# A change to a kernel

A Trainium2 kernel in raw Bass. Each change is traced through the code before it is run; then its result is given, and at the end why.

## The inputs

From the reference program:

~~~python
D_MODEL = 1024
BATCH = 1
SEQ = 256
DEPTH = 2
CHUNK = 64
N_META = 16
N_MIXERS = 2
EPS = 1e-6
GLA_HEADS = 4
GLA_KEY = D_MODEL // 2
GLA_DK = GLA_KEY // GLA_HEADS
GLA_DV = D_MODEL // GLA_HEADS
GLA_GATE_RANK = 16
GLA_TAU = 16.0
GLA_IN = 2 * GLA_KEY + 2 * D_MODEL
ATT_HEADS = 8
ATT_HEAD_DIM = D_MODEL // ATT_HEADS
KV_LATENT = 256
IDX_HEADS = 8
IDX_DIM = 64
TOPK_MAX = 256
Q_BLOCK = 128
DSA_IN = ATT_HEADS * ATT_HEAD_DIM + KV_LATENT + IDX_HEADS * IDX_DIM + IDX_DIM + IDX_HEADS
REL_BUCKETS = 32
REL_MAX_DIST = 128
D_FF = -(-(8 * D_MODEL) // (3 * 256)) * 256
N_GLA = (DEPTH + 1) // 2
N_DSA = DEPTH // 2
N_A = DEPTH // 2
N_B = DEPTH - N_A
LEFT_CHUNKS = 8
BAND = (LEFT_CHUNKS + 1) * CHUNK
PAD = LEFT_CHUNKS * CHUNK
D_RNN = D_MODEL
LRU_BLOCKS = 8
LRU_BW = D_RNN // LRU_BLOCKS
CONV_W = 4
LRU_C = 8.0
N_HEADS = 16
HEAD_DIM = D_MODEL // N_HEADS
MAX_REL = 2 * CHUNK
MIN_REL = -(CHUNK - 1)
NREL = MAX_REL - MIN_REL + 1
D_FF_2 = 4 * D_MODEL
def setup_inputs(seed=0):
    out = dict(first_inputs(seed))
    for name, value in second_inputs(seed + 1).items():
        if name != "x":
            out[name + "_2"] = value
    return out
def setup_inputs(seed=0):
    import zlib
    import numpy as np
    out = dict(_drawn_inputs(seed))
    spreads = {}
    factors = {'dsa_g_kv': 3.384,
     'a_b_gate_2': 8.0,
     'kv_norm_2': 4.582,
     'k_norm_2': 8.0,
     'b_norm_2': 8.0,
     'b_q_norm_2': 8.0,
     'b_rel_bias_2': 7.367}
    for name, (base, spread) in spreads.items():
        noise = np.random.default_rng([zlib.crc32(name.encode()), seed]).standard_normal(out[name].shape)
        drawn = base * np.exp(spread * noise) if base else spread * noise
        out[name] = __import__('jax').numpy.asarray(drawn.astype(out[name].dtype))
    for name, factor in factors.items():
        out[name] = (out[name] * factor).astype(out[name].dtype)
    return out
~~~

## The kernel

This version passes the check below. Parts that the changes do not touch are left out, as marked.

~~~python
from contextlib import ExitStack
import concourse.bass as bass
import numpy as np
from concourse import mybir
F32 = mybir.dt.float32
F32R = mybir.dt.float32r
BF16 = mybir.dt.bfloat16
ALU = mybir.AluOpType
ACT = mybir.ActivationFunctionType
AX = mybir.AxisListType
P = 128
D = 1024
KD = D // P
META = 16
SEQ = 256
# ... lines 16 to 28 left out
HEADS2, HD2 = 16, 64
# ... lines 30 to 34 left out
STEPS_AFTER_VALUES = [0, 2, 2, 2, 3, 2, 3, 2]
# ... lines 36 to 78 left out
C_ID, C_GSEL, C_HSEL, C_PAIR, C_GBRD = 0, 128, 160, 288, 290
# ... lines 80 to 105 left out
def skewed_biases(rel_bias, rel2):
# ... lines 107 to 109 left out
    bias2 = rel2[:, ::-1][:, at].transpose(1, 0, 2).copy()
# ... lines 111 to 119 left out
def build(nc, hT, weights, cols, w_a2, bias1_rows, bias2_rows, constants, outT):
    ctx = ExitStack()
    with ctx:
# ... lines 123 to 154 left out
        ident = con[:, C_ID:C_ID + P]
# ... lines 156 to 176 left out
        S = get("S", [P, 2, GLA_HEADS, GLA_DV])
# ... lines 178 to 217 left out
        at_pad = get("at_pad", [P, 40])
        at_hi = get("at_hi", [P, ATT_HEADS, SEQ], F32R)
        at_lo = get("at_lo", [P, ATT_HEADS, SEQ], F32R)
        stack.close()
        stack, get = region()
        gate2 = get("gate2", [P, KD, SEQ])
        rec = get("rec", [P, KD, SEQ + 3])
        xc = get("xc", [P, KD, SEQ])
        cv = get("cv", [P, 2, 2, SEQ])
        gsig = get("gsig", [P, KD, 2 * SEQ])
        a_s = get("a_s", [P, KD, SEQ])
        t_s = get("t_s", [P, KD, SEQ])
        b_s = get("b_s", [P, KD, SEQ])
        gelu_s = gate2
        lr_pad = get("lr_pad", [P, 40])
        lr_hi = get("lr_hi", [P, KD, SEQ], F32R)
        lr_lo = get("lr_lo", [P, KD, SEQ], F32R)
        stack.close()
        stack, get = region()
        y_s = get("y_s", [P, 2, SEQ])
        y2_s = get("y2_s", [P, 2, SEQ])
        m_hi = get("m_hi", [P, FF2T, SEQ], F32R)
        m_lo = get("m_lo", [P, FF2T, SEQ], F32R)
        stack.close()
        stack, get = region()
        xq_hi = get("xq_hi", [P, KD, SEQ], F32R)
        xq_lo = get("xq_lo", [P, KD, SEQ], F32R)
        k2 = get("k2", [P, KD, SEQ])
        v2 = get("v2", [P, 2, D])
        q2 = get("q2", [P, KD, SEQ])
        sq2 = get("sq2", [P, 4, SEQ])
        sq2_hi = get("sq2_hi", [P, 4, SEQ], F32R)
        sq2_lo = get("sq2_lo", [P, 4, SEQ], F32R)
        hsel = get("hsel", [P, P], F32R)
        hbrd = get("hbrd", [HEADS2, D], F32R)
        rstd_tok = get("rstd_tok", [P, 2])
        k2std = get("k2std", [HEADS2, SEQ])
        k2rs = get("k2rs", [HEADS2, SEQ])
        k2rs_hi = get("k2rs_hi", [HEADS2, SEQ], F32R)
        k2rs_lo = get("k2rs_lo", [HEADS2, SEQ], F32R)
        q2std = get("q2std", [HEADS2, 2, SEQ])
        q2rs = get("q2rs", [P, 2, 2 * HEADS2])
        gkq = get("gkq", [P, 1])
        bias2 = get("bias2", [P, HEADS2, SEQ])
        lg2 = get("lg2", [P, 2, 2, SEQ])
        pe2 = get("pe2", [P, 2, 2, SEQ])
        pn2 = get("pn2", [P, 2, 2, SEQ])
        pt2 = get("pt2", [P, 2, 2 * SEQ])
        nmx2 = get("nmx2", [P, 2 * HEADS2])
        rs2 = get("rs2", [P, 2 * HEADS2])
        ri2 = get("ri2", [P, 2 * HEADS2])
        o2_hi, o2_lo = xq_hi, xq_lo
        stack.close()
        def bank(name):
            return ctx.enter_context(nc.psum_tensor(name, [P, 512], F32))
        acc = [bank(f"acc{b}") for b in range(4)]
        stat = bank("stat")
        pa = [bank("pa0"), bank("pa1")]
        pt = bank("pt")
        spread_bank = [pa[0], pt, acc[2], acc[3]]
# ... lines 278 to 283 stand in the diff
        hi_ready = sem("hi_ready")
        lo_ready = sem("lo_ready")
        units_used = sem("units_used")
        acc_free = sem("acc_free")
        h_loaded = [sem(f"h_loaded{n}") for n in range(4)]
        in_loaded = sem("in_loaded")
        setup = sem("setup")
        sq_ready = sem("sq_ready")
        sq_added = sem("sq_added")
        xhi_ready = sem("xhi_ready")
        x_ready = sem("x_ready")
        stat_ready = sem("stat_ready")
        std_ready = sem("std_ready")
        rstd_ready = sem("rstd_ready")
        dve_own = sem("dve_own")
        sems = {}
        def s_(name):
            if name not in sems:
                sems[name] = sem(name)
            return sems[name]
        own = [0]
        def own_wait(dve, ins):
            own[0] += 1
            ins.then_inc(dve_own, 1)
            dve.wait_ge(dve_own, own[0])
        def col(name, n=0):
            return par[:, COLS[name] + n:COLS[name] + n + 1]
        def dcol(name, n):
            return par[:, bass.ds(n + COLS[name], 1)]
        def tile_read(phase, n=0):
            return n + (MT[phase] + 1)
        NORMS = ["mix0", "ffn0", "mix1", "ffn1", "final", "mlp0", "att2", "mlp1"]
        NORM = {n: k for k, n in enumerate(NORMS)}
        XN = {"mix0": 0, "ffn0": 1, "mix1": 2, "ffn1": 3, "lru": 4, "mlp0": 5, "att2": 6, "mlp1": 7}
        block = ctx.enter_context(nc.Block())
        @block.sync
        def _(sp):
            sp.dma_start(par[:, :], cols).then_inc(s_("par_loaded"), 16)
            sp.dma_start(w_raw[:, 0, 0:HALF], weights[0, :, 0:HALF]).then_inc(s_("first_raw"), 16)
            for quarter in range(4):
                n = slice(2 * quarter, 2 * quarter + 2)
                sp.dma_start(h[:, n, :], hT[:, n, :]).then_inc(h_loaded[quarter], 16)
                if quarter == 0:
                    sp.dma_start(w_raw[:, 0, HALF:], weights[0, :, HALF:]).then_inc(raw_loaded[0], 16)
            for u in range(1, RING):
                sp.dma_start(w_raw[:, u, :], weights[u, :, :]).then_inc(raw_loaded[u], 16)
            sp.dma_start(a2[:, :], w_a2).then_inc(in_loaded, 16)
            sp.dma_start(con[:, :], constants).then_inc(in_loaded, 16)
            def reload_rings(first, stop):
                with sp.Fori(first, stop) as i:
                    for s in range(RING):
                        sp.wait_ge(lo_ready, i * RING + (s + 1 - RING))
                        sp.dma_start(w_raw[:, s, :], weights[bass.ds(i * RING + s, 1), :, :]
                                     .rearrange("a p n -> p (a n)")).then_inc(raw_loaded[s], 16)
            gate_units = [FIRST["lru_in"] + e for e, item in enumerate(LRU_IN) if item[0] == "g"]
            ring_a, ring_b = (gate_units[0] + RING) // RING, (gate_units[1] + RING) // RING + 1
            reload_rings(1, ring_a)
            for u in range(ring_a * RING, ring_b * RING):
                if u - RING in gate_units:
                    sp.wait_ge(units_used, u + 1 - RING)
# ... lines 344 to 356 left out
        def _(pool):
# ... lines 358 to 421 left out
            for k in range(HEADS2):
# ... lines 423 to 427 left out
                pool.tensor_tensor(pn2[:, k % 2, :, 0:n], pe2[:, k % 2, :, 0:n], scale, ALU.mult)\
# ... lines 429 to 431 left out
        def _(act):
            def split_hi(u, slot, turns):
# ... lines 434 to 436 left out
                nc.scalar.copy(w_hi[:, slot, :], w_raw[:, slot, :]).then_inc(hi_ready, 1)
# ... lines 438 to 470 left out
            nc.scalar.copy(spl[:, 0:1], eps[:, 0:1]).then_inc(s_("act_awake"), 1)
            act.wait_ge(s_("first_raw"), 16)
            nc.scalar.copy(w_hi[:, 0, 0:HALF], w_raw[:, 0, 0:HALF]).then_inc(s_("first_hi"), 1)
            act.wait_ge(s_("par_loaded"), 16)
            act.wait_ge(setup, 5)
            for n in range(KD):
                act.wait_ge(h_loaded[n // 2], 16)
                make_x("norm_mix0", n, allt)
                if n == 1:
                    act.wait_ge(raw_loaded[0], 16)
                    nc.scalar.copy(w_hi[:, 0, HALF:], w_raw[:, 0, HALF:]).then_inc(hi_ready, 1)
# ... lines 482 to 528 left out
            def lead_gated(n):
                act.wait_ge(s_("gated"), n + 1)
                nc.scalar.copy(ga_hi[:, n, allt], o_T[:, n, :]).then_inc(s_("ga_hi_ready"), 1)
# ... lines 532 to 541 left out
            def gated_mlp(layer, tok):
# ... lines 543 to 557 left out
                def lead(n, p):
                    act.wait_ge(s_("mid_ready"), n + (base + 1))
                    nc.scalar.copy(mid_hi[:, bass.ds(n, 1), 0:tok.stop - tok.start], mid_s[:, p:p + 1, tok])\
# ... lines 561 to 590 left out
            for n in range(2):
                act.wait_ge(s_("cn_ready"), n + 1)
                nc.scalar.copy(c_hi[:, n, :], c_T[:, n, :]).then_inc(s_("chi_ready"), 1)
# ... lines 594 to 604 left out
            for i in range(8):
# ... lines 606 to 611 left out
                nc.scalar.copy(kh[:, i, :], acc[i % 4][:, 0:T]).then_inc(s_("kh_copied"), 1)
# ... lines 613 to 615 left out
            for g in range(6):
# ... lines 617 to 626 left out
                nc.scalar.copy(vh[0:n, b, k * 512:(k + 1) * 512], acc[g % 4][0:n, :]).then_inc(s_("vh_copied"), 1)
            nc.scalar.copy(ident_r[:, :], ident).then_inc(s_("ident_r_ready"), 1)
            for m in range(2):
                ahead("dsa_q2nd", m)
            for t in range(2 * ATT_HEADS + 4):
                if 2 <= t < 2 * ATT_HEADS + 2:
# ... lines 633 to 637 left out
                    nc.scalar.copy(pt1[:, k % 2, 0:n], trans1[k % 2][:, 0:n]).then_inc(s_("pt1_ready"), 1)
# ... lines 639 to 648 left out
                if t >= 4 and t % 2 == 0:
                    hd = t // 2 - 2
                    act.wait_ge(s_("pv1"), 2 * hd + 2)
                    nc.scalar.copy(at_hi[:, hd, :], acc[hd % 4][:, 0:SEQ]).then_inc(s_("at_hi_ready"), 1)
# ... lines 653 to 701 left out
            def lead_out(n):
                act.wait_ge(s_("lru_mid"), n + 1)
                nc.scalar.copy(lr_hi[:, n, :], b_s[:, n, :]).then_inc(s_("lr_hi_ready"), 1)
# ... lines 705 to 758 left out
            def relu_mlp(layer, norm):
                base = FF2T * layer
                ph = f"mlp{layer}_in"
                def lead(n, j):
                    act.wait_ge(s_("y2_ready"), n + (base + 1))
                    nc.scalar.copy(m_hi[:, bass.ds(n, 1), :], y2_s[:, j % 2:j % 2 + 1, :])\
                        .then_inc(s_("m_hi_ready"), 1)
                def step(i, j):
                    ahead(ph, j, 4, i)
                    if j or not isinstance(i, int):
                        lead(4 * i + (j - 1), j - 1)
                    else:
                        root(norm, xt)
                    act.wait_ge(acc_free, tile_read(ph, 4 * i + j))
                    nc.scalar.activation(y2_s[:, j % 2, :], y_s[:, j % 2, :], ACT.Square).then_inc(s_("y2_ready"), 1)
                for j in range(4):
                    step(0, j)
                with act.Fori(1, FF2T // 4) as i:
                    for j in range(4):
                        step(i, j)
                lead(FF2T - 1, 3)
            relu_mlp(0, "mlp0")
            residual("mlp0_out", 4, "kv_norm", xt, xs_hi)
            def square2(i, src):
                if i >= 4:
                    act.wait_ge(s_("sq2_added"), i - 3)
                nc.scalar.activation(sq2[:, i % 4, :], src, ACT.Square).then_inc(s_("sq2_ready"), 1)
                if i >= LATE_SQUARES:
                    return
                act.wait_ge(s_("sq2_ready"), i + 1)
                nc.scalar.copy(sq2_hi[:, i % 4, :], sq2[:, i % 4, :]).then_inc(s_("sq2_hi_ready"), 1)
            for m in range(KD):
                ahead("k2", m)
                if m == 0:
                    root("att2", xt)
                nc.scalar.activation(xq_hi[:, m, :], h[:, m, xt], ACT.Copy, scale=col("b_norm", m))\
                    .then_inc(s_("xq_hi_ready"), 1)
                act.wait_ge(acc_free, tile_read("k2", m))
                square2(m, k2[:, m, :])
                if m == 0:
                    nc.scalar.copy(hsel[:, :], con[:, C_HSEL:C_HSEL + P]).then_inc(s_("hsel_ready"), 1)
                if m == 5:
                    nc.scalar.copy(hbrd[:, :], con[0:HEADS2, C_HBRD:C_HBRD + D]).then_inc(s_("hbrd_ready"), 1)
            def query_root(half):
                act.wait_ge(s_("q2ss_ready"), half + 1)
                nc.scalar.activation(q2std[:, half, :], query_bank[half][0:HEADS2, 0:SEQ], ACT.Sqrt,
                                     bias=eps[0:HEADS2, 1:2]).then_inc(s_("q2std_ready"), 1)
            def query_unit(m):
                ahead("q2", m)
                if m == 1:
                    act.wait_ge(s_("k2rs_ready"), 1)
                    nc.scalar.copy(k2rs_hi[:, :], k2rs[:, :]).then_inc(s_("k2rs_hi_ready"), 1)
                if m == 6:
                    query_root(0)
                act.wait_ge(acc_free, tile_read("q2", m))
                square2(KD + m, q2[:, m, :])
                if m == 0:
                    act.wait_ge(s_("k2ss_ready"), 1)
                    nc.scalar.activation(k2std[:, :], stat[0:HEADS2, 0:SEQ], ACT.Sqrt, bias=eps[0:HEADS2, 0:1],
                                         scale=1.0 / HD2).then_inc(s_("k2std_ready"), 1)
            def attention_step(t, cast=None):
                if 3 <= t < HEADS2 + 3:
                    k = t - 3
                    act.wait_ge(s_("ptr2"), k + 1)
# ... lines 823 to 829 stand in the diff
                    n = SEQ if t % 2 else P
                    act.wait_ge(s_("max2"), t + 1)
                    if t >= 2:
                        act.wait_ge(s_("norm2"), t - 1)
                    for g in range(2):
                        ins = nc.scalar.activation(pe2[:, t % 2, g, 0:n], lg2[:, t % 2, g, 0:n], ACT.Exp,
                                                   bias=nmx2[:, 2 * t + g:2 * t + g + 1],
                                                   accum_out=rs2[:, 2 * t + g:2 * t + g + 1])
                    ins.then_inc(s_("exp2"), 1)
                if t >= 5 and t % 2:
                    m = (t - 5) // 2
                    act.wait_ge(s_("pv2"), 2 * m + 2)
                    nc.scalar.copy(o2_hi[:, m, :], acc[2 + m % 2][:, 0:SEQ]).then_inc(s_("o2_hi_ready"), 1)
            def evict_values(k):
                dims = slice(k // 2 * SEQ, (k // 2 + 1) * SEQ)
                act.wait_ge(units_used, FIRST["v2"] + k + 1)
                act.wait_ge(s_("rstd_turned"), 1)
                for b in range(2):
                    nc.scalar.activation(v2[:, b, dims], acc[0][:, b * SEQ:(b + 1) * SEQ], ACT.Copy,
                                         scale=rstd_tok[:, b:b + 1]).then_inc(s_("v2_copied"), 1)
            t = 0
            for m in range(KD):
                query_unit(m)
            for k in range(KD):
                if k == 1:
                    query_root(1)
                if k == 0:
                    ahead("v2", 0)
                if k % 2:
                    evict_values(k)
                for i in range(STEPS_AFTER_VALUES[k]):
                    attention_step(t, k if i == 1 else None)
                    t += 1
            for t in range(t, HEADS2 + 5):
                attention_step(t)
            residual("o2", 1, "mlp_norm1", xt, xs_hi)
            relu_mlp(1, "mlp1")
            for k in range(4 * KD):
                ahead("mlp1_out", k)
        @block.tensor
        def _(pe):
            def unit(u, slot, out, xh, xl, tok, first, last, ntiles=TILES, k0=0, gate=None):
                pe.wait_ge(lo_ready, u + 1)
                for n in range(ntiles):
                    if gate is not None:
                        pe.wait_ge(gate[0], gate[1] + k0 + n + 1)
                    wh = w_hi[:, slot, n * P:(n + 1) * P]
                    wl = w_lo[:, slot, n * P:(n + 1) * P]
                    k = k0 + n
                    nc.tensor.matmul(out, wh, xh[:, k, tok], start=first and n == 0, stop=False)
                    nc.tensor.matmul(out, wh, xl[:, k, tok], start=False, stop=False)
                    ins = nc.tensor.matmul(out, wl, xh[:, k, tok], start=False, stop=last and n == ntiles - 1)
                return ins.then_inc(units_used, 1)
            def four(phase, k, mt, stride, i, xh, xl, tok, gate=None, kunits=1, ktail=TILES, norm=None, norm_at=0):
                n = tok.stop - tok.start
                for j in range(4):
                    m = mt + j + (4 * i if stride else 0)
                    if not (isinstance(m, int) and m < 4):
                        pe.wait_ge(acc_free, m - 3)
# ... lines 889 to 909 left out
            def keep_warm(out, count):
                for _ in range(count):
                    nc.tensor.matmul(out[:, 0:P], ones[:, :], ones[:, :], start=True, stop=True)
            keep_warm(pt, WARM_UP)
# ... lines 914 to 955 left out
            def to_tokens(i):
                lo, hi = TOKEN_TILES[i]
                for part, (src, first, out) in enumerate([(v_T, 0, pa[0]), (k_T, 0, pt), (v_T, 4, stat)]):
# ... lines 959 to 964 left out
                    for g in range(4):
                        ins = nc.tensor.transpose(out[0:hi - lo, g * P:(g + 1) * P], src[:, first + g, lo:hi], ident)
# ... lines 967 to 1071 left out
            for qt in range(2):
                ins = nc.tensor.transpose(pt[:, qt * IDX_HEADS:(qt + 1) * IDX_HEADS],
# ... lines 1074 to 1158 left out
            def transpose1(t):
# ... lines 1160 to 1168 left out
                for b0 in key_blocks(t):
                    ins = nc.tensor.transpose(trans1[t % 2][:, b0:b0 + P], pn1[:, t % 2, b0:b0 + P], ident)
# ... lines 1171 to 1296 left out
            def head_squares(i):
                m = i % KD
                out, start, stop = (stat, 0, KD - 1) if i < KD else (pt, 0, 3) if m < 4 else (stat, 4, KD - 1)
                sel = hsel[:, 16 * m:16 * m + 16]
                if i >= LATE_SQUARES:
                    pe.wait_ge(s_("sq2_ready"), i + 1)
                    nc.tensor.matmul(out[0:HEADS2, 0:SEQ], con[:, C_HSEL + 16 * m:C_HSEL + 16 * m + 16], sq2[:, i % 4, :],
# ... lines 1304 to 1308 left out
                nc.tensor.matmul(out[0:HEADS2, 0:SEQ], sel, sq2_hi[:, i % 4, :], start=m == start, stop=False)
                nc.tensor.matmul(out[0:HEADS2, 0:SEQ], sel, sq2_lo[:, i % 4, :], start=False, stop=m == stop)                    .then_inc(s_("sq2_added"), 1)
            def spread_key_scale(m):
                if m >= 2:
                    pe.wait_ge(s_("k2n_ready"), m - 1)
                sel = hbrd[:, P * m:P * (m + 1)]
                if m == 0:
                    pe.wait_ge(s_("hbrd_ready"), 1)
                nc.tensor.matmul(pa[m % 2][:, 0:SEQ], sel, k2rs_hi[:, :], start=True, stop=False)
                nc.tensor.matmul(pa[m % 2][:, 0:SEQ], sel, k2rs_lo[:, :], start=False, stop=True)\
                    .then_inc(s_("k2rs_spread"), 1)
            for m in range(KD):
                u = FIRST["k2"] + m
                pe.wait_ge(acc_free, MT["k2"] + m - 3)
                unit(u, u % RING, acc[m % 4][:, 0:SEQ], xs_hi, xs_lo, xt, True, True,
                     gate=(x_ready, 8 * XN["att2"]) if m == 0 else None)
                if m == 0:
                    sum_squares("att2", xt)
                if m >= 3:
                    head_squares(m - 3)
                if m == 5:
                    for b in range(2):
                        ins = nc.tensor.transpose(pt[:, b * P:(b + 1) * P], rstd[:, META + b * P:META + (b + 1) * P],
                                                  ident)
                    ins.then_inc(s_("rstd_psum"), 1)
            def value_unit(k):
                u = FIRST["v2"] + k
                pe.wait_ge(lo_ready, u + 1)
                if k == 0:
                    pe.wait_ge(acc_free, tile_read("q2", 4))
                elif k % 2 == 0:
                    pe.wait_ge(s_("v2_copied"), k)
                for c in range(4):
                    n = 4 * (k % 2) + c
                    wh = w_hi[:, u % RING, 2 * c * P:2 * (c + 1) * P]
                    wl = w_lo[:, u % RING, 2 * c * P:2 * (c + 1) * P]
                    for b in range(2):
                        keys = slice(META + b * P, META + (b + 1) * P)
                        out = acc[0][:, b * SEQ:(b + 1) * SEQ]
                        nc.tensor.matmul(out, xs_hi[:, n, keys], wh, start=(n == 0 and b == 0), stop=False)
                        nc.tensor.matmul(out, xs_lo[:, n, keys], wh, start=False, stop=False)
                        ins = nc.tensor.matmul(out, xs_hi[:, n, keys], wl, start=False,
                                               stop=(n == KD - 1 and b == 1))
                ins.then_inc(units_used, 1)
            def scores2(t):
                m, qt = t // 2, t % 2
                n = SEQ if qt else P
                if t == 0:
                    pe.wait_ge(s_("k2n_ready"), KD)
                if t == 1:
                    pe.wait_ge(s_("q2rs_ready"), 2)
                    pe.wait_ge(acc_free, tile_read("q2", 5))
                elif t:
                    pe.wait_ge(s_("logits2"), t - 1)
                if t % 2 == 0:
                    pe.wait_ge(acc_free, tile_read("q2", m))
                for g in range(2):
                    nc.tensor.matmul(score2_bank[t][g][:, 0:n],
                                     q2[HD2 * g:HD2 * (g + 1), m, qt * P:(qt + 1) * P],
                                     k2[HD2 * g:HD2 * (g + 1), m, 0:n], start=True, stop=True).then_inc(s_("qk2"), 1)
# ... lines 1369 to 1382 stand in the diff
                blocks = qt + 1
                pe.wait_ge(s_("pt2_ready"), t + 1)
                pe.wait_ge(s_("v2_copied"), m // 2 * 2 + 2)
                if m >= 2 and qt == 0:
                    pe.wait_ge(s_("o2_ready"), m - 1)
                for g in range(2):
                    hd = 2 * m + g
                    for b in range(blocks):
                        c = (g * blocks + b) * P
                        ins = nc.tensor.matmul(acc[2 + m % 2][HD2 * g:HD2 * (g + 1), qt * P:(qt + 1) * P],
                                               v2[:, b, hd * HD2:(hd + 1) * HD2], pt2[:, qt, c:c + P],
                                               start=(b == 0), stop=(b == blocks - 1))
                ins.then_inc(s_("pv2"), 1)
            def attention_step(t):
                if t < HEADS2:
                    scores2(t)
                if 3 <= t < HEADS2 + 3:
# ... lines 1400 to 1405 stand in the diff
                    ins = nc.tensor.transpose(query_bank[half][:, b * HEADS2:(b + 1) * HEADS2],
                                              q2std[:, half, b * P:(b + 1) * P], con[0:HEADS2, C_ID:C_ID + HEADS2])
                ins.then_inc(s_("q2std_turned"), 1)
            for m in range(KD):
                u = FIRST["q2"] + m
                pe.wait_ge(acc_free, MT["q2"] + m - 3)
                unit(u, u % RING, acc[m % 4][:, 0:SEQ], xq_hi, xq_lo, st, True, True,
                     gate=(s_("xq_ready"), 0) if m == 0 else None)
                if m == 0:
                    for i in (5, 6, 7):
                        head_squares(i)
                    pe.wait_ge(s_("sq2_added"), KD)
                    pe.nop().then_inc(s_("k2ss_ready"), 1)
                if m == 2:
                    pe.wait_ge(s_("rstd_turned"), 1)
                if m == 6:
                    pe.wait_ge(s_("k2std_ready"), 1)
                if m >= 2:
                    head_squares(KD + m - 2)
                if m == 2:
                    pe.wait_ge(s_("k2rs_lo_ready"), 1)
                if 2 <= m < 6:
                    spread_key_scale(2 * m - 4)
                    spread_key_scale(2 * m - 3)
                if m == 5:
                    pe.wait_ge(s_("sq2_added"), KD + 4)
                    pe.nop().then_inc(s_("q2ss_ready"), 1)
                if m == 6:
                    turn_query_roots(0)
            t = 0
            for k in range(KD):
                value_unit(k)
                if k == 0:
                    head_squares(2 * KD - 2)
                    head_squares(2 * KD - 1)
                    pe.wait_ge(s_("sq2_added"), 2 * KD)
# ... lines 1442 to 1450 stand in the diff
                    pe.wait_ge(s_("v2_copied"), KD)
                    pe.wait_ge(lo_ready, FIRST["o2"] + 2)
                for j in range(2):
                    u = FIRST["o2"] + j
                    out = acc[0][:, j * SEQ:(j + 1) * SEQ]
                    wh = w_hi[:, u % RING, n * P:(n + 1) * P]
                    wl = w_lo[:, u % RING, n * P:(n + 1) * P]
                    nc.tensor.matmul(out, wh, o2_hi[:, n, :], start=(n == 0 and j == 0), stop=False)
                    nc.tensor.matmul(out, wh, o2_lo[:, n, :], start=False, stop=False)
                    ins = nc.tensor.matmul(out, wl, o2_hi[:, n, :], start=False, stop=(n == KD - 1 and j == 1))
                    if n == KD - 1:
                        ins.then_inc(units_used, 1)
            for n in OUT_AFTER_STEP[HEADS2 - 1]:
                output_pair(n)
            for t in range(HEADS2, HEADS2 + 4):
                attention_step(t)
                for n in OUT_AFTER_STEP[t]:
                    output_pair(n)
            for j in (2, 3):
                u = FIRST["o2"] + j
                unit(u, u % RING, acc[j][:, 0:SEQ], o2_hi, o2_lo, st, True, True)
            for j in range(4):
                u = FIRST["o2"] + 4 + j
                pe.wait_ge(acc_free, MT["o2"] + max(j + 1, 2))
                unit(u, u % RING, acc[j][:, 0:SEQ], o2_hi, o2_lo, st, True, True)
            relu_mlp(1, "mlp1")
        @block.vector
        def _(dve):
            V = nc.vector
            def split_lo(u, slot):
                dve.wait_ge(hi_ready, u + 1)
                V.tensor_tensor(w_lo[:, slot, :], w_raw[:, slot, :], w_hi[:, slot, :].bitcast(F32), ALU.subtract)\
                    .then_inc(lo_ready, 1)
            def ahead(phase, k, stride=0, i=0):
                b = FIRST[phase] + k + AHEAD
                if stride == 0:
                    if b < UNITS:
                        split_lo(b, b % RING)
                else:
                    split_lo(b + stride * i, b % RING)
            def unit_done(phase, k, stride=0, i=0):
                b = FIRST[phase] + k + 1
                dve.wait_ge(units_used, b + stride * i if stride else b)
            def scaled(out, bank_ap, tok):
                return V.tensor_tensor(out, bank_ap, rstd[:, tok], ALU.mult).then_inc(acc_free, 1)
            def make_x_lo(gain, n, tok, nth, hi=x_hi, lo=x_lo):
                dve.wait_ge(xhi_ready, 8 * nth + n + 1)
                V.scalar_tensor_tensor(out=lo[:, n, tok], in0=h[:, n, tok], scalar=col(gain, n),
                                       in1=hi[:, n, tok].bitcast(F32), op0=ALU.mult, op1=ALU.subtract)\
                    .then_inc(x_ready, 1)
            def inverse(norm, tok):
                dve.wait_ge(std_ready, NORM[norm] + 1)
                V.reciprocal(rstd[:, tok], std[:, tok]).then_inc(rstd_ready, 1)
                dve.wait_ge(rstd_ready, NORM[norm] + 1)
            def residual(phase, kunits, gain, norm, tok, hi=x_hi, lo=x_lo):
                n_tok = tok.stop - tok.start
                for n in range(KD):
                    for k in range(kunits - 1):
                        ahead(phase, kunits * n + k)
# ... lines 1510 to 1585 left out
            def copy_tokens(i):
                n = TOKEN_TILES[i][1] - TOKEN_TILES[i][0]
                for part, (to, first, bank_) in enumerate([(v_tok, 0, pa[0]), (k_tok, 0, pt), (v_tok, 512, stat)]):
# ... lines 1589 to 1740 left out
            V.tensor_scalar(widx[:, :, :], pt[:, 0:2 * IDX_HEADS].rearrange("p (q h) -> p q h", q=2),
# ... lines 1742 to 2017 left out
                    dve.wait_ge(s_("m_hi_ready"), n + (base + 1))
                    V.tensor_tensor(m_lo[:, bass.ds(n, 1), :], y2_s[:, j % 2:j % 2 + 1, :],
                                    m_hi[:, bass.ds(n, 1), :].bitcast(F32), ALU.subtract).then_inc(s_("m_ready"), 1)
                def turn(i):
                    for j in range(4):
                        unit_done(ph, j, 4, i)
                        V.scalar_tensor_tensor(out=y_s[:, j % 2, :], in0=acc[j][:, 0:SEQ], scalar=0.0, in1=rstd[:, xt],
                                               op0=ALU.max, op1=ALU.mult).then_inc(acc_free, 1)
                        if j or not isinstance(i, int):
                            ahead(ph, j, 4, i)
                        if j or not isinstance(i, int):
                            trail(4 * i + (j - 1), j - 1)
                ahead(ph, 0)
                inverse(norm, xt)
                turn(0)
                with dve.Fori(1, FF2T // 4) as i:
                    turn(i)
                trail(FF2T - 1, 3)
            relu_mlp(0, "mlp0")
            residual("mlp0_out", 4, "kv_norm", "att2", xt, xs_hi, xs_lo)
            ahead("k2", 0)
            inverse("att2", xt)
            own_wait(dve, V.tensor_tensor(gkq[:, :], col("k_norm"), col("q_norm"), ALU.mult))
            for m in range(KD):
                unit_done("k2", m)
                scaled(k2[:, m, :], acc[m % 4][:, 0:SEQ], xt)
                if m:
                    ahead("k2", m)
                dve.wait_ge(s_("xq_hi_ready"), m + 1)
                V.scalar_tensor_tensor(out=xq_lo[:, m, :], in0=h[:, m, xt], scalar=col("b_norm", m),
                                       in1=xq_hi[:, m, :].bitcast(F32), op0=ALU.mult, op1=ALU.subtract)\
                    .then_inc(s_("xq_ready"), 1)
                if m == 6:
                    dve.wait_ge(s_("rstd_psum"), 1)
                    V.tensor_copy(rstd_tok[:, :], pt[:, 0:SEQ].rearrange("p (b t) -> p b t", b=2)[:, :, 0])\
                        .then_inc(s_("rstd_turned"), 1)
            def scale_key(m):
                dve.wait_ge(s_("k2rs_spread"), m + 1)
                V.scalar_tensor_tensor(out=k2[:, m, :], in0=k2[:, m, :], scalar=gkq[:, 0:1], in1=pa[m % 2][:, 0:SEQ],
                                       op0=ALU.mult, op1=ALU.mult).then_inc(s_("k2n_ready"), 1)
            def query_unit(m):
                if m == 1:
                    dve.wait_ge(s_("k2std_ready"), 1)
                    V.reciprocal(k2rs[:, :], k2std[:, :]).then_inc(s_("k2rs_ready"), 1)
                unit_done("q2", m)
                scaled(q2[:, m, :], acc[m % 4][:, 0:SEQ], xt)
                if m == 1:
                    dve.wait_ge(s_("k2rs_hi_ready"), 1)
                    V.tensor_tensor(k2rs_lo[:, :], k2rs[:, :], k2rs_hi[:, :].bitcast(F32), ALU.subtract)\
                        .then_inc(s_("k2rs_lo_ready"), 1)
                if 2 <= m < 6:
                    scale_key(2 * m - 4)
                    scale_key(2 * m - 3)
                ahead("q2", m)
            def query_scale(half):
                dve.wait_ge(s_("q2std_turned"), half + 1)
                V.reciprocal(q2rs[:, half, :], query_bank[half][:, 0:2 * HEADS2]).then_inc(s_("q2rs_ready"), 1)
                dve.wait_ge(s_("q2rs_ready"), half + 1)
            def trail_heads(m):
                dve.wait_ge(s_("o2_hi_ready"), m + 1)
                V.tensor_tensor(o2_lo[:, m, :], acc[2 + m % 2][:, 0:SEQ], o2_hi[:, m, :].bitcast(F32), ALU.subtract)\
                    .then_inc(s_("o2_ready"), 1)
            def attention_step(t):
                if t < HEADS2:
                    m, qt = t // 2, t % 2
                    n = SEQ if qt else P
                    off = SEQ - n
                    dve.wait_ge(s_("qk2"), 2 * t + 2)
                    if t >= 2:
                        dve.wait_ge(s_("exp2"), t - 1)
                    for g in range(2):
                        hd = 2 * m + g
                        ins = V.scalar_tensor_tensor(out=lg2[:, qt, g, 0:n], in0=score2_bank[t][g][:, 0:n],
                                                     scalar=q2rs[:, m // 4, qt * HEADS2 + hd:qt * HEADS2 + hd + 1],
                                                     in1=bias2[:, hd, off:off + n], op0=ALU.mult, op1=ALU.add)
                    ins.then_inc(s_("logits2"), 1)
                if 1 <= t <= HEADS2:
                    k = t - 1
                    dve.wait_ge(s_("exp2"), k + 1)
                    V.reciprocal(ri2[:, 2 * k:2 * k + 2], rs2[:, 2 * k:2 * k + 2]).then_inc(s_("ri2_ready"), 1)
                if t < HEADS2:
                    dve.wait_ge(s_("logits2"), t + 1)
                    V.tensor_reduce(nmx2[:, 2 * t:2 * t + 2], lg2[:, qt, :, 0:n], AX.X, ALU.max, negate=True)\
                        .then_inc(s_("max2"), 1)
                if t >= 6 and t % 2 == 0:
                    trail_heads((t - 6) // 2)
            t = 0
            for m in range(KD):
                query_unit(m)
                if m == 6:
                    query_scale(0)
                    dve.wait_ge(s_("bias2_loaded"), 16)
            for k in range(KD):
                if k == 1:
                    query_scale(1)
                for _ in range(STEPS_AFTER_VALUES[k]):
                    attention_step(t)
                    t += 1
                ahead("v2", k)
            for t in range(t, HEADS2 + 5):
                attention_step(t)
            for m in range(KD):
                unit_done("o2", max(m, 1))
                src = acc[0][:, m * SEQ:(m + 1) * SEQ] if m < 2 else acc[m % 4][:, 0:SEQ]
                V.tensor_tensor(h[:, m, xt], h[:, m, xt], src, ALU.add).then_inc(acc_free, 1)
                ahead("o2", m)
                make_x_lo("mlp_norm1", m, xt, XN["mlp1"], xs_hi, xs_lo)
            relu_mlp(1, "mlp1")
            for n in range(KD):
                for k in range(4):
                    ahead("mlp1_out", 4 * n + k)
                unit_done("mlp1_out", 4 * n + 3)
                last = V.tensor_tensor(h[:, n, xt], h[:, n, xt], acc[n % 4][:, 0:SEQ], ALU.add).then_inc(acc_free, 1)
def pack(w):
    k, m = w.shape
    return w.reshape(k // P, P, m // P, P).transpose(2, 0, 1, 3)
def units(tiles):
    n = tiles.shape[0] // TILES
    return tiles.reshape(n, TILES, P, P).transpose(0, 2, 1, 3).reshape(n, P, TILES * P)
def weight_stream(inp):
    out = np.zeros((UNITS, P, TILES * P), np.float32)
    def put(phase, tiles):
        flat = tiles.reshape(-1, P, P)
        u = units(flat)
        out[FIRST[phase]:FIRST[phase] + len(u)] = u
    def padded(w, cols):
        p = np.zeros((w.shape[0], cols), np.float32)
        p[:, :w.shape[1]] = w
        return p
    g = inp["gla_w_in"][0]
    put("q", pack(g[:, 0:512]))
    put("k", pack(g[:, 512:1024]))
    put("v", pack(g[:, 1024:2048]))
    put("r", pack(g[:, 2048:3072]))
    put("a1", pack(padded(inp["gla_w_a1"][0], P)))
    put("gla_out", pack(inp["gla_w_out"][0]))
    for layer in range(2):
        w = pack(inp["ffn_w_in"][layer])
        both = np.stack([w[:FFT], w[FFT:]], axis=1)
        put(f"ffn{layer}_in", both)
        w = pack(inp["ffn_w_out"][layer])
        full = np.zeros((KD, 3 * TILES, P, P), np.float32)
        full[:, :FFT] = w
        put(f"ffn{layer}_out", full)
    d = inp["dsa_w_in"][0]
    s1, s2, s3, s4 = 1024, 1280, 1792, 1856
    small = np.concatenate([d[:, s1:s2], padded(d[:, s3:], P)], axis=1)
    put("dsa_c", pack(small))
# ... lines 2166 to 2240 left out
~~~

## The check

Each version is built for the chip and then run in the instruction-level simulator with its race detector on. The run must end, and the outputs must be finite and agree with the reference within bounds. A version can fail by a data race, a semaphore race, a deadlock, NaN or inf, wrong values, a read of memory that it has not written, or a refusal by the build. The simulator fills memory that was never written with NaN and refuses most reads of bytes that still belong to an earlier tile.

## Change 1, to the kernel above

~~~diff
--- before.py
+++ after.py
@@ -278,6 +278,7 @@
         gate_bank = [pa[0], pa[1], pt, stat]
         score2_bank = [[pa[0], pa[1]] if t % 2 == 0 else [stat, acc[1]] for t in range(HEADS2)]
         query_bank = [pt, stat]
+        trans2 = [acc[2 + t // 2 % 2][:, SEQ:2 * SEQ] if t % 2 == 0 else pt[:, :] for t in range(HEADS2)]
         trans1 = [pt, stat]
         state_bank = [[acc[2], acc[3]], [pa[0], pa[1]], [pt, stat], [pa[0], pa[1]], [pt, stat]]
         raw_loaded = [sem(f"raw_loaded{s}") for s in range(RING)]
@@ -823,7 +824,7 @@
                     if k >= 2:
                         act.wait_ge(s_("pv2"), k - 1)
                     c = 2 * SEQ if k % 2 else 2 * P
-                    nc.scalar.copy(pt2[:, k % 2, 0:c], pt[:, 0:c]).then_inc(s_("pt2_ready"), 1)
+                    nc.scalar.copy(pt2[:, k % 2, 0:c], trans2[k][:, 0:c]).then_inc(s_("pt2_ready"), 1)
                 if cast is not None:
                     ahead("v2", cast)
                 if t < HEADS2:
@@ -1369,14 +1370,14 @@
             def transpose2(t):
                 blocks = 2 if t % 2 else 1
                 pe.wait_ge(s_("norm2"), t + 1)
-                if t:
-                    pe.wait_ge(s_("pt2_ready"), t)
+                if t > 1:
+                    pe.wait_ge(s_("pt2_ready"), t - 1)
                 else:
                     pe.wait_ge(s_("q2rs_ready"), 1)
                 for g in range(2):
                     for b in range(blocks):
                         c = (g * blocks + b) * P
-                        ins = nc.tensor.transpose(pt[:, c:c + P], pn2[:, t % 2, g, b * P:(b + 1) * P], ident)
+                        ins = nc.tensor.transpose(trans2[t][:, c:c + P], pn2[:, t % 2, g, b * P:(b + 1) * P], ident)
                 ins.then_inc(s_("ptr2"), 1)
             def values2(t):
                 m, qt = t // 2, t % 2
@@ -1400,6 +1401,15 @@
                     transpose2(t - 3)
                 if t >= 4:
                     values2(t - 4)
+            def two_steps(t):
+                for step in (t, t + 1):
+                    scores2(step)
+                for step in (t, t + 1):
+                    if step >= 3:
+                        transpose2(step - 3)
+                for step in (t, t + 1):
+                    if step >= 4:
+                        values2(step - 4)
             def turn_query_roots(half):
                 pe.wait_ge(s_("q2std_ready"), half + 1)
                 for b in range(2):
@@ -1442,9 +1452,11 @@
                     pe.nop().then_inc(s_("q2ss_ready"), 1)
                 if k == 1:
                     turn_query_roots(1)
-                for _ in range(STEPS_AFTER_VALUES[k]):
-                    attention_step(t)
-                    t += 1
+                if STEPS_AFTER_VALUES[k]:
+                    two_steps(t)
+                for step in range(t + 2, t + STEPS_AFTER_VALUES[k]):
+                    attention_step(step)
+                t += STEPS_AFTER_VALUES[k]
             def output_pair(n):
                 pe.wait_ge(s_("o2_ready"), n + 1)
                 if n == 0:
~~~

### Trace

1. Hunks in order.
 - Head: adds `trans2`. Even t gives columns 256:512 of acc[2] or acc[3] (`2 + t // 2 % 2`), odd t gives `pt`.
 - ACT: the copy into `pt2` reads `trans2[k][:, 0:c]`, with c = 256 (k even) or 512 (k odd).
 - PE `transpose2`: the wait on `pt2_ready` goes from t to t - 1 and applies for t > 1. t = 0 and 1 wait on `q2rs_ready` >= 1. The output is `trans2[t]`.
 - PE adds `two_steps(t)`: scores of t and t+1, transposes t-3 and t-2, values t-4 and t-3.
 - The PE loop after `value_unit(k)` calls `two_steps(t)` first, then `attention_step` for a third step.

2. Shapes. Even t has blocks = 1, so c is 0 and 128, which fits the 256-column slice; the copy reads the 256 columns just written. Odd t writes and reads all 512 columns of `pt`. The transposes are fp32 SBUF to PSUM with the same `ident`. Every operand remains legal.

3. Loop count. `STEPS_AFTER_VALUES` = 0,2,2,2,3,2,3,2 gives pairs starting at t = 0, 2, 4, 6, 9, 11, 14. The third steps are 8 and 13. The total is 16 = HEADS2, and the tail loop from 16 continues. No step is skipped or repeated.

4. Can the relaxed wait overwrite `pt` early? transpose2(3) waits `pt2_ready` >= 2, meaning copies k = 0 and 1 are done, and copy 1 was the last reader of `pt`. transpose2(15) waits for 14, which covers copy 13. For t = 1, `pt` last held the half-0 query roots, and `q2rs_ready` >= 1 marks their read. Bank `pt` holds.

5. First use of acc[2] and acc[3]. transpose2(0) writes acc[2] after `norm2` >= 1. That chain runs through `ri2` of DVE step 1, which follows every `query_unit` and its `scaled` read of acc[2] and acc[3]. DVE's increments come in instruction order and the chain goes through dependent results, so both banks are read out by then.

6. Does the new PE order deadlock? Take two_steps(6).
 - scores2(7) waits `logits2` >= 6, the logits of step 5. Those need exp of step 3, which sits after the ACT copy k = 0; transpose2(0) was issued in two_steps(2).
 - transpose2(4) waits `norm2` >= 5, from exp of step 4 and DVE step 5. ACT step 4 needs `ptr2` >= 2, given by transpose2(1) in two_steps(4).
 - values2(3) waits `pt2_ready` >= 4, the ACT copy in step 6. That needs `ptr2` >= 4 (just issued) and `pv2` >= 2 (values2(1), from two_steps(4)).
 - For an odd start, two_steps(11): values2(8) waits `o2_ready` >= 3, from DVE step 10. It needs `o2_hi` of m = 2 in ACT step 9, with `pv2` >= 6, and values2(5) was issued in two_steps(9). `v2_copied` >= 6 comes from evict_values(5).
 All of these can be met, so no cycle appears.

7. Accumulation bits. Per the Trainium skill's PSUM page, a start-flagged matmul clears bits for the whole bank in the written quadrants. An even transpose and the values share a bank, but the b = 0, b = 1 pairs of `values2` are adjacent on PE with no transpose between them. Finished data in columns 0:256 is not cleared. No sum is lost.

8. Who else touches acc[2 + m % 2] around transpose2(2m)? `values2` of m - 2 filled columns 0:256 of that bank. ACT reads them with `nc.scalar.copy(o2_hi[:, m, :], acc[2 + m % 2][:, 0:SEQ])`, and DVE with `V.tensor_tensor(o2_lo[:, m, :], acc[2 + m % 2][:, 0:SEQ], ...)`. Before the change, the next PE write to the bank was `values2(2m)`, behind `if m >= 2 and qt == 0: pe.wait_ge(s_("o2_ready"), m - 1)`. Now transpose2(2m) writes the bank earlier, and it has no `o2_ready` wait. Does another wait stand in for it?

9. Take m = 2: transpose2(4) in two_steps(6), bank acc[2]. The readers are head pair 0: ACT at the end of step 5, and DVE `trail_heads(0)` at the end of step 6 (`t >= 6 and t % 2 == 0`). PE's waits before transpose2(4):
 - scores2(6) and scores2(7): `logits2` >= 5 and >= 6. The sixth is DVE step 5, before `trail_heads(0)`.
 - `norm2` >= 5: needs `ri2` of k = 4 from DVE step 5 and exp of step 4. Both precede the readers.
 - `pt2_ready` >= 3: ACT copy k = 2 at the start of step 5, ahead of exp 5 and the `o2_hi` copy.
 - value_unit(4): `v2_copied` >= 4, from ACT evict_values(3), before ACT step 4. Its `lo_ready` comes from a DVE split; by DVE program order, even `ahead("v2", 3)` precedes step 6.
 - transpose2(3): `norm2` >= 4 and `pt2_ready` >= 2, both older.
 - values2(2) and values2(3), with their waits, come after transpose2(4).
 So neither `o2_ready` >= 1 nor `o2_hi_ready` >= 1 is implied. The DVE read of acc[2] is unordered with the PE write, and so is the ACT read.

10. Are disjoint columns enough? PE writes 256:512 and the readers take 0:256, with all four quadrants involved on both sides. The Trainium skill's PSUM page says a TensorE write against a VectorE or ScalarE access of one bank and quadrant raises `PSUM_COLLISION` even at disjoint columns, and that guarding goes by bank. The columns do not rescue it.

11. Does it recur? Middle trip: transpose2(8), m = 4, in two_steps(11), against `trail_heads(2)` at the end of DVE step 10. scores2(12) waits `logits2` >= 11, which is step 10's logits, issued before `trail_heads(2)`. Open again. Late trip: transpose2(12) in two_steps(14) has `logits2` >= 14 (step 13), while `trail_heads(4)` is in step 14. Open too. For transpose2(14) in step 17, `output_pair` waits depend on `OUT_AFTER_STEP`, which is left out; the finding does not need it.

12. Other new reads. ACT's `pt2` copy of acc[2 + m % 2] waits `ptr2`, and values2(2m) waits `pt2_ready` >= 2m + 1 before writing that bank, so that pair is ordered. The same ACT copy can also meet `trail_heads(m - 2)` on DVE, as a second consequence of the same gap.

13. Weighing. Values in disjoint columns would be right, and the waits have no cycle. The fault is a missing order between the even transposes and the readers of head pair m - 2 in the same bank, first at transpose2(4). The likely outcome is a report of a PSUM bank race from the detector.

Verdict before the run: it fails with a data race (chance of passing: 7 in 100).

### Result

The version failed with a data race.

~~~text
PsumBankConflict: PSUM bank conflict (core 0): PE WRITE(acc2) and the earlier Activation READ(acc2) both use PSUM bank 2, partitions 0-31, and nothing orders them: the earlier instruction is Activation instruction #827 and engine PE is only synchronized with Activation instructions through #823.
Prior Instruction I-2029 : ACT TensorCopy wait:S[pv2]>=2 out=[dt.float32r@xq_hi_set:[[2048, 128], [1, 256]]] in=[dt.float32@acc2_set:[[512, 128], [1, 256]]]  update:S[o2_hi_ready]++1
Current Instruction I-8582 :  PE Matmult wait:S[pt2_ready]>=3 out=[dt.float32@acc2_set+256:[[512, 128], [1, 128]]] in=[dt.float32@con_set:[[1826, 128], [1, 128]], dt.float32@pn2_set:[[1024, 128], [1, 128]]] start_tensor_calc=True stop_tensor_calc=True is_transpose=True tile_size=(128, 128) tile_position=(0, 0) 
~~~

## Trying a fix

Step 9 found this fault: the PE write, behind `pt2_ready` >= 3, is `transpose2(4)`; Activation #827, behind `pv2` >= 2, is the `o2_hi` copy of head pair 0, beyond #823. The transpose itself needs `o2_ready` >= m - 1; the wait in `values2` comes too late. Steps 11 and 12 share this cure.

~~~diff
--- before.py
+++ after.py
@@ -1371,4 +1371,6 @@
                 blocks = 2 if t % 2 else 1
                 pe.wait_ge(s_("norm2"), t + 1)
+                if t >= 4 and t % 2 == 0:
+                    pe.wait_ge(s_("o2_ready"), t // 2 - 1)
                 if t > 1:
                     pe.wait_ge(s_("pt2_ready"), t - 1)
~~~

`o2_ready` follows the DVE read, which itself waits for the ACT copy, so one wait orders both. The new risk is deadlock. The tightest case is `transpose2(12)`, needing `trail_heads(4)` in DVE step 14: `scores2(14)` is already issued, and `values2(9)` and `transpose2(10)` came in step 13. `transpose2(14)` needs `values2(11)`, issued in `two_steps(14)`. No cycle appears; left-out Pool waits leave a small doubt. Chance of passing: 91 in 100.

The patched version passed the check.

The pass confirms that the added `o2_ready` wait closes the reported race without a deadlock or wrong values in the simulator; the patched version was not run on a chip. It cures the fault: even-t transposes wait for both earlier readers. It gives up the overlap with those reads, and PE's later instructions are held behind the same wait. The try called `transpose2(12)` the tightest case; `transpose2(4)` in `two_steps(6)`, which needs `trail_heads(0)` in DVE step 6, is equally tight. The two-step order and `trans2` stay. The wait in `values2` now repeats one already met, and may remain.

## Why change 1 failed

The deciding rule, from the Trainium skill's PSUM page, is to order accesses by bank and quadrant, not by columns. Before the change, the `o2_ready` wait in `values2` guarded the bank's next PE write; a new, earlier first write has to come after the same reads. An overlap on a chip does harm: colliding reads mostly return wrong data.

The trace in hindsight. Step 9 decided the case, and step 10 applied the bank rule to it; both hold.

Step 11's "Open again" for `transpose2(8)` skipped `value_unit(6)`, which waits for `lo_ready`. The claim stands all the same. The value of `AHEAD` is left out, but it is at least 2: `output_pair(0)` waits for the split of the second o2 unit, and the last DVE split before `unit_done("o2", 1)` is `ahead("v2", 7)`, so a value of 1 would deadlock. The split that `value_unit(6)` awaits therefore comes no later than `ahead("v2", 4)`, before DVE step 9 and so before `trail_heads(2)`.

The failing run settled whether disjoint columns suffice. The second consequence in step 12 is absent from the patched version, since `ptr2` for an even transpose now follows `o2_ready`. The failing run could not test step 6's freedom from deadlock; the patched version, with one more wait, ran to the end.

To carry over. When scratch output moves into unused columns of a PSUM bank that other engines still read, check that the new first write is ordered after those reads in every quadrant they share, by the bank's release wait or by an earlier wait that implies it; a wait on a later write to that bank does not cover it.
